# A change to a kernel

A Trainium2 kernel in raw Bass. Each change is traced through the code before it is run; then its result is given, and at the end why.

## The inputs

From the reference program:

~~~python
D_MODEL = 1024
BATCH = 1
SEQ = 256
DEPTH = 2
MIX_WIDTH = D_MODEL
GMLP_WIDTH = MIX_WIDTH // 2
N_GMLP_HEADS = 8
GMLP_HEAD_DIM = GMLP_WIDTH // N_GMLP_HEADS
CHUNK = 128
DIFF_WIDTH = MIX_WIDTH - GMLP_WIDTH
N_DIFF_HEADS = 4
DIFF_V_DIM = DIFF_WIDTH // N_DIFF_HEADS
DIFF_HEAD_DIM = DIFF_V_DIM // 2
BLOCK_Q = 128
IN_WIDTH = 2 * GMLP_WIDTH + 3 * DIFF_WIDTH
D_FF = ((8 * D_MODEL // 3 + 127) // 128) * 128
N_EXPERTS = 8
TOP_K = 2
D_FF_EXPERT = D_FF
N_DENSE = (DEPTH + 1) // 2
N_MOE = DEPTH // 2
N_MOD = 6
EPS = 1e-6
kernel_name = "hybrid_gmlp_diffattn_moe_adaln"
_drawn_inputs = setup_inputs
def setup_inputs(seed: int = 0) -> dict:
    key = jax.random.key(seed)
    ks = jax.random.split(key, 32)
    f32 = jnp.float32
    nrm = lambda k, shape, s: jax.random.normal(k, shape, f32) * s
    D = D_MODEL
    return {
        "x": nrm(ks[0], (BATCH, SEQ, D), 1.0),
        "c": nrm(ks[1], (BATCH, D), 1.0),
        "w_ada": nrm(ks[2], (DEPTH, D, N_MOD * D), 0.5 * D ** -0.5),
        "b_ada": nrm(ks[3], (DEPTH, N_MOD * D), 0.02),
        "norm1_g": 1.0 + nrm(ks[4], (DEPTH, D), 0.02),
        "norm2_g": 1.0 + nrm(ks[5], (DEPTH, D), 0.02),
        "w_in": nrm(ks[6], (DEPTH, D, IN_WIDTH), D ** -0.5),
        "w_out": nrm(ks[7], (DEPTH, MIX_WIDTH, D), MIX_WIDTH ** -0.5),
        "gmlp_vnorm_g": 1.0 + nrm(ks[8], (DEPTH, GMLP_WIDTH), 0.02),
        "gmlp_ws": nrm(ks[9], (DEPTH, N_GMLP_HEADS, CHUNK, CHUNK), CHUNK ** -0.5),
        "gmlp_bs": 1.0 + nrm(ks[10], (DEPTH, N_GMLP_HEADS, CHUNK), 0.1),
        "lam_q1": nrm(ks[11], (DEPTH, DIFF_HEAD_DIM), 0.1),
        "lam_k1": nrm(ks[12], (DEPTH, DIFF_HEAD_DIM), 0.1),
        "lam_q2": nrm(ks[13], (DEPTH, DIFF_HEAD_DIM), 0.1),
        "lam_k2": nrm(ks[14], (DEPTH, DIFF_HEAD_DIM), 0.1),
        "diff_subln_g": 1.0 + nrm(ks[15], (DEPTH, DIFF_V_DIM), 0.02),
        "ffn_w_gate": nrm(ks[16], (N_DENSE, D, D_FF), D ** -0.5),
        "ffn_w_up": nrm(ks[17], (N_DENSE, D, D_FF), D ** -0.5),
        "ffn_w_down": nrm(ks[18], (N_DENSE, D_FF, D), D_FF ** -0.5),
        "w_router": nrm(ks[19], (N_MOE, D, N_EXPERTS), D ** -0.5),
        "moe_w_gate": nrm(ks[20], (N_MOE, N_EXPERTS, D, D_FF_EXPERT), D ** -0.5),
        "moe_w_up": nrm(ks[21], (N_MOE, N_EXPERTS, D, D_FF_EXPERT), D ** -0.5),
        "moe_w_down": nrm(ks[22], (N_MOE, N_EXPERTS, D_FF_EXPERT, D), D_FF_EXPERT ** -0.5),
        "final_g": 1.0 + nrm(ks[23], (D,), 0.02),
    }
def setup_inputs(seed=0):
    import zlib
    import numpy as np
    out = dict(_drawn_inputs(seed))
    spreads = {}
    factors = {'norm1_g': 7.039,
     'norm2_g': 3.762,
     'gmlp_vnorm_g': 8.0,
     'lam_q1': 4.446,
     'lam_k1': 4.929,
     'lam_q2': 6.103,
     'lam_k2': 5.383,
     'diff_subln_g': 25.076,
     'final_g': 8.525}
    for name, (base, spread) in spreads.items():
        noise = np.random.default_rng([zlib.crc32(name.encode()), seed]).standard_normal(out[name].shape)
        drawn = base * np.exp(spread * noise) if base else spread * noise
        out[name] = __import__('jax').numpy.asarray(drawn.astype(out[name].dtype))
    for name, factor in factors.items():
        out[name] = (out[name] * factor).astype(out[name].dtype)
    return out
~~~

## The kernel

This version passes the check below. Parts that the changes do not touch are left out, as marked.

~~~python
import math
from contextlib import ExitStack
import numpy as np
import concourse.bass as bass
from concourse import mybir
from concourse.alu_op_type import AluOpType as ALU
ACT = mybir.ActivationFunctionType
AX = mybir.AxisListType
F32 = mybir.dt.float32
F32R = mybir.dt.float32r
I32 = mybir.dt.int32
U32 = mybir.dt.uint32
P = 128
D = 1024
KT = D // P
SEQ = 256
NT = SEQ // P
# ... lines 18 to 26 left out
NE = 8
# ... lines 28 to 39 left out
SLOTS = 96
ROUNDS_MAX = -(-SEQ // SLOTS)
# ... lines 42 to 102 left out
def trunk(nc, t, out):
# ... lines 104 to 125 left out
    with ctx:
        at = [(nc.sbuf_base + 63) // 64 * 64]
        def sb(name, shape, dt=F32, offset=None):
            size = int(np.prod(shape[1:])) * 4
            size = (size + 31) // 32 * 32
            where = at[0] if offset is None else offset
            assert where + size <= nc.sbuf_usable_end, (name, where + size)
            h = nc.alloc_sbuf_tensor_at(name, shape, dt, offset=where)
            if offset is None:
                at[0] += size
            return h
# ... lines 137 to 145 left out
        ident_r = sb("ident_r", [P, P], F32R)
        ident = ident_r[:, :].bitcast(F32)
        upto = sb("upto", [P, P])
        future = sb("future", [P, P], F32R)
# ... lines 150 to 163 left out
        lam_exp = sb("lam_exp", [P, 2, DEPTH])
        lam = sb("lam", [P, DEPTH])
        w_route = sb("w_route", [P, KT, NE])
        base = at[0]
        hT_hi = sb("hT_hi", [P, KT, SEQ], F32R)
        hT_lo = sb("hT_lo", [P, KT, SEQ], F32R)
        z = sb("z", [P, NT, INW])
        wsT = sb("wsT", [P, NG, P])
        ws_raw = sb("ws_raw", [P, NG, P])
        at_ws = at[0] - NG * P * 4
        aT = sb("aT", [P, 3 * P], offset=at_ws)
        subln = sb("subln", [P, DV])
        gstat = sb("gstat", [P, 4 * NG * NT])
        hstat = sb("hstat", [P, 2, 16])
        vgain = sb("vgain", [P, GW], offset=at_ws + NG * P * 2)
        hT = sb("hT", [P, KT, SEQ], offset=base)
        lam_rows = sb("lam_rows", [P, 4, DEPTH, DH], offset=base + 2 * KT * SEQ * 4 + NT * INW * 4)
        raw_ones = sb("raw_ones", [P, P], offset=base + P * 4)
        raw_future = sb("raw_future", [P, P], offset=base + 2 * P * 4)
        raw_ident = sb("raw_ident", [P, P], offset=base + 3 * P * 4)
        c_rows = sb("c_rows", [KT, P], offset=base + 4 * P * 4)
        bsT = sb("bsT", [P, NG])
        qT = sb("qT", [P, NH, SEQ], offset=at_mod + SH1 * D * 4)
        kT = sb("kT", [P, NH, SEQ], offset=at_mod + SC1 * D * 4)
        vsq = sb("vsq", [P, NT, GW], offset=at_mod + SH1 * D * 4)
        aT_odd = sb("aT_odd", [P, 3 * P], offset=at_mod + SC1 * D * 4)
        def prob(h, m, cols):
            c0 = 3 * CB if h % 2 == 0 else 0
            return z[:, m, c0 + cols.start:c0 + cols.stop]
        zbase = base + 2 * KT * SEQ * 4
        h_tok = sb("h_tok", [P, NT, D], offset=zbase)
        y_scaled = sb("y_scaled", [P, 2, CB], offset=zbase + NT * D * 4)
        y_scaled_end = sb("y_scaled_end", [P, 2, CB], offset=zbase + NT * INW * 4)
        silu_b = sb("silu_b", [P, 2, 2, P], offset=zbase + NT * D * 4)
        o = zbase + NT * D * 4 + 2 * CB * 4
        f_silu = sb("f_silu", [P, NT, FB], offset=o); o += NT * FB * 4
        junk = sb("junk", [P, CB], offset=o - NT * FB * 4)
        f_act = sb("f_act", [P, NT, FB], offset=o); o += NT * FB * 4
        fT_hi = sb("fT_hi", [P, NT, FB], F32R, offset=o); o += NT * FB * 4
        fT_lo = sb("fT_lo", [P, NT, FB], F32R, offset=o); o += NT * FB * 4
        fT_hi_end = sb("fT_hi_end", [P, NT, FB], F32R, offset=zbase + D * 4)
        fT_lo_end = sb("fT_lo_end", [P, NT, FB], F32R, offset=zbase + D * 4 + NT * FB * 4)
        more_hi = sb("more_hi", [P, NB, SUB], F32R, offset=at_mod)
        more_lo = sb("more_lo", [P, 2, SUB], F32R, offset=at_mod + NB * SUB * 4)
        more_lo2 = sb("more_lo2", [P, SUB], F32R, offset=at_ada + 2 * NT * P * 4)
        assert (NB + 2) * SUB <= G2 * D and 2 * NT * P + SUB <= 5 * CB
        o = base
        hg = sb("hg", [P, D], offset=o); o += D * 4
        y_sb = sb("y_sb", [P, D], offset=o); o += D * 4
        put = sb("put", [P, NT * P], offset=o); o += NT * P * 4
        gate_of = sb("gate_of", [P, NT, ROUNDS_MAX * NE], offset=o); o += NT * ROUNDS_MAX * NE * 4
# ... lines 215 to 221 stand in the diff
        mT_lo_end = sb("mT_lo_end", [P, 2 * SLOTS], F32R, offset=o); o += 2 * SLOTS * 4
        assert o <= base + 2 * KT * SEQ * 4
        o = base + 2 * KT * SEQ * 4
        m_htok = sb("m_htok", [P, NT, D], offset=o)
        rows_hi = sb("rows_hi", [P, NT, D], F32R, offset=at_w)
        rows_lo = sb("rows_lo", [P, NT, D], F32R, offset=at_w + NB * SUB * 4)
        y_pairs = [sb(f"y_pairs{a}", [P, 2, D], offset=o + a * NT * D * 4) for a in range(NT)]
        o += NT * D * 4
        r_hT = sb("r_hT", [P, KT, SEQ], offset=o)
        o += NT * D * 4
        hgT_hi = sb("hgT_hi", [P, KT, SLOTS], F32R, offset=o); o += KT * SLOTS * 4
        hgT_lo = sb("hgT_lo", [P, KT, SLOTS], F32R, offset=o); o += KT * SLOTS * 4
        slot_int = sb("slot_int", [P, P], I32, offset=o)
        raw_before = sb("raw_before", [P, P], offset=o + P * 4)
        before = sb("before", [P, P], offset=o + FB * 4)
        m_silu = sb("m_silu", [P, MB], offset=o); o += MB * 4
        m_act = sb("m_act", [P, MB], offset=o); o += MB * 4
        at_mT = at_ada + 2 * NT * P * 4 + SUB * 4
        mT_hi = sb("mT_hi", [P, MB // P * SLOTS], F32R, offset=at_mT)
        mT_lo = sb("mT_lo", [P, MB // P * SLOTS], F32R, offset=at_mT + MB // P * SLOTS * 4)
        assert at_mT + 2 * (MB // P) * SLOTS * 4 <= at_rows
        pick = sb("pick", [P, NT, SLOTS], F32R, offset=at_ada)
        pick_last = sb("pick_last", [P, NT, SLOTS], offset=at_ada + NT * SLOTS * 4)
        slot_of = sb("slot_of", [P, NT, ROUNDS_MAX * NE + 1], offset=o); o += 224
        logit = sb("logit", [P, NT, NE], offset=o); o += 64
        top = sb("top", [P, NT, 8], offset=o); o += 64
        top_i = sb("top_i", [P, NT, 8], U32, offset=o); o += 64
        top_f = sb("top_f", [P, NT, 8], offset=o); o += 64
        gap = sb("gap", [P, NT, 1], offset=o); o += 32
        e2 = sb("e2", [P, NT, 1], offset=o); o += 32
        w12 = sb("w12", [P, NT, 2], offset=o); o += 32
        wsum = sb("wsum", [P, NT, 1], offset=o); o += 32
        hit = sb("hit", [P, NT, 2, NE], offset=o); o += NT * 2 * NE * 4
        mask = sb("mask", [P, NT, NE], offset=o); o += 64
        most = sb("most", [P, ROUNDS_MAX], offset=o); o += 32
        rounds_f = sb("rounds_f", [P, ROUNDS_MAX], offset=o); o += 32
        rounds = sb("rounds", [P, 2], I32, offset=o); o += 32
        slot_no = sb("slot_no", [P, P], offset=at_rows)
        assert o <= nc.sbuf_usable_end, o
        def hi_of(s):
            if s < S_MOE:
                return w_hi[:, s % NB, :]
            b = (s - S_MOE) % NB_MOE
            return more_hi[:, b, :] if b < NB else w_hi[:, (s - NB_MOE) % NB, :]
        def lo_of(s):
            if s < S_MOE:
                return w_lo[:, s % NB, :]
            b = (s - S_MOE) % NB_MOE
            if b < NB:
                return more_lo[:, b, :] if b < 2 else more_lo2[:, :]
            return w_lo[:, (s - NB_MOE) % NB, :]
        h_rows = nc.dram_tensor("h_rows", (SEQ, D), F32, kind="Internal").ap()
        y_rows = nc.dram_tensor("y_rows", (2 * SEQ + SLOTS, D), F32, kind="Internal").ap()
        bank = [ctx.enter_context(nc.psum_tensor(f"bank{i}", [P, 512], F32)) for i in range(8)]
# ... lines 276 to 284 left out
        def score_bank(h, m):
            return bank[3 + 2 * (h % 2) + m]
# ... lines 287 to 455 left out
        def expert_source(e, kind, b, part):
            name = "moe_w_" + kind.split()[0]
            v = t[name][0].rearrange("e (k p) n -> e p k n", p=P)
            if kind == "down":
                k0 = MB // P * b + 2 * part
                v = v[bass.ds(e, 1), :, k0:k0 + 2, :]
            elif kind in ("gate", "up"):
                v = v[bass.ds(e, 1), :, :, MB * b:MB * b + M_WIDTH[b]]
            else:
                v = v[bass.ds(e, 1), :, 4 * part:4 * part + 4, MB * b:MB * b + MB]
# ... lines 466 to 519 left out
        def _(sp):
# ... lines 521 to 542 left out
            def load_expert(e, turn):
                for j, (kind, b, part) in enumerate(EXPERT):
# ... lines 545 to 547 left out
                    sp.wait_ge(split_done, turn * EXPERT_SPLITS + freed(ahead - RING, past))
# ... lines 549 to 556 left out
            n_turns = sp.value_load(rounds[0:1, 0:1], min_val=NE, max_val=ROUNDS_MAX * NE)
            with sp.If(n_turns > NE):
                with sp.Fori(NE, n_turns) as turn:
                    load_expert(turn & (NE - 1), turn)
            for n, (a, half) in enumerate(BY_TILE):
                cols = slice(CB * half, CB * half + CB)
# ... lines 563 to 567 left out
        def _(pool):
# ... lines 569 to 575 left out
            pool.tensor_copy(ident_r[:, :], raw_ident[:, :]).then_inc(ident_done, 1)
# ... lines 577 to 585 left out
            pool.tensor_copy(future[:, :], raw_future[:, :]).then_inc(consts, 1)
# ... lines 587 to 592 left out
            def shift_h(i, dst, piece, quarters=(0, 2)):
                for n in quarters:
                    a, half = BY_HALF[n]
                    pool.wait_ge(h_scaled, 4 * i + n + 1)
                    cols = slice(CB * half, CB * half + CB)
# ... lines 598 to 650 left out
            def gather_tokens(turn):
                pool.wait_ge(idx_done, turn + 1)
                pool.sem_inc(gather_on, 1)
                pool.indirect_dma_start(out=hg[0:SLOTS, :], out_offset=None, in_=h_rows,
                                        in_offset=bass.IndirectOffsetOnAxis(ap=idx[0:SLOTS, 0:1], axis=0))\
                    .then_inc(hg_in, 16)
            def store_output(turn):
                pool.wait_ge(y_out, turn * 2 + 2)
                pool.wait_ge(row_now, turn + 1)
                pool.sem_inc(store_on, 1)
                pool.indirect_dma_start(out=y_rows, out_offset=bass.IndirectOffsetOnAxis(ap=idx[0:SLOTS, 2:3], axis=0),
                                        in_=y_sb[0:SLOTS, :], in_offset=None).then_inc(y_sent, 16)
            pool.dma_start(y_rows[0:2 * SEQ, :].rearrange("(p r) d -> p r d", r=4),
                           y_sb[:, :].unsqueeze(1).to_broadcast([P, 4, D])).then_inc(y_clear, 16)
# ... lines 665 to 668 left out
            n_last = pool.value_load(rounds[0:1, 1:2], min_val=NE - 1, max_val=ROUNDS_MAX * NE - 1)
# ... lines 670 to 682 left out
        def _(act):
            steps = [0]
            def then(ins):
                steps[0] += 1
                ins.then_inc(act_step, 1)
                act.wait_ge(act_step, steps[0])
# ... lines 689 to 700 left out
            def std_of_rows(i, junk):
                for n, (a, half) in enumerate(BY_TILE if i == 0 else BY_HALF):
# ... lines 703 to 706 left out
                    cols = slice(CB * half, CB * half + CB)
# ... lines 708 to 714 left out
            def row_square(i, a, half):
                wait_rows(act, (x_step, x_own), i - 1, a, half)
                cols = slice(CB * half, CB * half + CB)
# ... lines 718 to 787 left out
            act.activation(silu_b[:, :, :, :], silu_c[:, :].rearrange("p (h k) -> p h k", h=2)[:, :, 0:2]
                           .unsqueeze(3).to_broadcast([P, 2, 2, P]), ACT.Copy).then_inc(silu_b_done, 1)
# ... lines 790 to 793 left out
            for layer in range(DEPTH):
# ... lines 795 to 824 left out
                def exponentials(h):
# ... lines 826 to 829 left out
                    for m in range(2):
                        for a in range(NT):
                            cols = slice(0, P) if a == 0 else slice(P, 3 * P)
                            act.activation(prob(h, m, cols), score_bank(h, m)[:, cols], ACT.Exp,
# ... lines 834 to 1011 left out
            def expert_out(turn):
                act.wait_ge(y_free, turn + 1)
                act.wait_ge(split_used, turn * EXPERT_SPLITS + S_MOE)
# ... lines 1015 to 1039 left out
            n_last = act.value_load(rounds[0:1, 1:2], min_val=NE - 1, max_val=ROUNDS_MAX * NE - 1)
            def turn(i, last):
# ... lines 1042 to 1056 left out
                def first_rows_scaled(a):
                    act.wait_ge(yg_in[a], 16)
                    for half in range(2):
                        cols = slice(CB * half, CB * half + CB)
# ... lines 1061 to 1089 left out
            with act.Fori(0, n_last) as i:
                turn(i, False)
            turn(n_last, True)
            std_of_rows(2 * DEPTH, h_tok)
        @blk.vector
        def _(dve):
            steps = [0]
            def then(ins):
                steps[0] += 1
                ins.then_inc(dve_step, 1)
                dve.wait_ge(dve_step, steps[0])
# ... lines 1101 to 1159 left out
            def norm(i, a_piece, b_piece, dst, quarters=range(4)):
                order = BY_HALF if a_piece is not None else BY_TILE
                for n in quarters:
# ... lines 1163 to 1166 left out
                    cols = slice(CB * half, CB * half + CB)
# ... lines 1168 to 1180 left out
            def row_scaled(i, n, a, half, piece, dst):
                cols = slice(CB * half, CB * half + CB)
                wait_rows(dve, (x_step, x_own), i - 1, a, half)
                dve.tensor_tensor(dst[:, a, cols], x[:, a, cols], mod[:, piece, cols], ALU.mult).then_inc(h_scaled, 1)
            def row_norm(i, n, a, half, piece, dst):
# ... lines 1186 to 1188 left out
                cols = slice(CB * half, CB * half + CB)
# ... lines 1190 to 1193 left out
            def row_update(stage, order, n, src, piece):
# ... lines 1195 to 1200 left out
                cols = slice(CB * half, CB * half + CB)
# ... lines 1202 to 1242 left out
            for layer in range(DEPTH):
# ... lines 1244 to 1270 left out
                def mixer_rows():
                    for g in range(2):
                        dve.wait_ge(ws_mm, 2 * layer + g + 1)
                        dve.tensor_tensor(wsT[:, 4 * g:4 * g + 4, :],
                                          bank[4 + g][:, :].rearrange("p (g n) -> p g n", g=4),
                                          upto[:, :].unsqueeze(1).to_broadcast([P, 4, P]), ALU.mult).then_inc(ws_out, 1)
# ... lines 1277 to 1284 left out
                def head_max(h):
                    st = hstat[:, h % 2, :]
                    dve.wait_ge(sc_mm, NH * layer + h + 1)
                    for m in range(2):
                        for a in range(NT):
                            cols = slice(0, P) if a == 0 else slice(P, 3 * P)
                            ins = dve.reduce_max(st[:, 2 * m + a:2 * m + a + 1], score_bank(h, m)[:, cols], AX.X)
# ... lines 1292 to 1294 left out
                def head_maps(h):
# ... lines 1296 to 1298 left out
                    then(dve.tensor_tensor(st[:, 14:16], st[:, 14:16], lam[:, layer:layer + 1].to_broadcast([P, 2]), ALU.mult))
                    parts = [slice(0, P), slice(P, 3 * P)]
# ... lines 1301 to 1378 left out
                def gates_scaled():
                    dve.wait_ge(vrstd_done, layer + 1)
                    for a in range(NT):
                        dve.wait_ge(v_step2, NT * layer + a + 1)
                        vg = z[:, a, GW:2 * GW].rearrange("p (g n) -> p g n", g=NG)
                        dve.tensor_tensor(vg, vg, gstat[:, NG * a:NG * a + NG].unsqueeze(2).to_broadcast([P, NG, GD]),
# ... lines 1385 to 1492 left out
                        if n < 3:
                            dve.wait_ge(down_end, n + 1)
                        else:
                            dve.wait_ge(split_used, S_FFN + EXPERT_SPLITS)
                        row_update(1, BY_TILE, n, bank[n], G2)
                    in_lo(1, 0)
                    down_update(0)
                    down_update(1)
                    row_scaled(2, 0, 0, 0, SC1, h_tok)
                    row_scaled(2, 1, 0, 1, SC1, h_tok)
                    row_norm(2, 0, 0, 0, SH1, h_tok)
                    down_update(2)
                    tile_lo(3, 0, 0)
                    in_lo(1, 1)
                    row_norm(2, 1, 0, 1, SH1, h_tok)
                    down_update(3)
                    tile_lo(3, 0, 1)
                    in_lo(1, 2)
                    row_scaled(2, 2, 1, 0, SC1, h_tok)
                    row_scaled(2, 3, 1, 1, SC1, h_tok)
                    row_norm(2, 2, 1, 0, SH1, h_tok)
                    row_norm(2, 3, 1, 1, SH1, h_tok)
                    tile_lo(3, 1, 0)
                    tile_lo(3, 1, 1)
                else:
                    for n in range(3):
                        out_update(BY_HALF, n)
                    row_scaled(3, 0, 0, 0, SC2, m_htok)
                    row_scaled(3, 1, 0, 1, SC2, m_htok)
                    row_norm(3, 0, 0, 0, SH2, m_htok)
                    out_update(BY_HALF, 3)
                    row_norm(3, 1, 0, 1, SH2, m_htok)
                    row_scaled(3, 2, 1, 0, SC2, m_htok)
                    row_scaled(3, 3, 1, 1, SC2, m_htok)
                    row_norm(3, 2, 1, 0, SH2, m_htok)
                    row_norm(3, 3, 1, 1, SH2, m_htok)
            for a in range(NT):
                dve.wait_ge(rows_hi_done, a + 1)
                dve.tensor_tensor(rows_lo[:, a, :], m_htok[:, a, :], rows_hi[:, a, :].bitcast(F32), ALU.subtract)\
                   .then_inc(rows_lo_done, 1)
            dve.wait_ge(logit_mm, 1)
            then(dve.tensor_copy(logit[:, :, :], bank[5][:, 0:NT * NE].rearrange("p (a e) -> p a e", a=NT)))
            for a in range(NT):
                then(dve.max(top[:, a, :], logit[:, a, :]))
                then(dve.max_index(top_i[:, a, :], top[:, a, :], logit[:, a, :]))
            dve.tensor_tensor(gap[:, :, :], top[:, :, 1:2], top[:, :, 0:1], ALU.subtract).then_inc(gap_done, 1)
            then(dve.tensor_copy(top_f[:, :, :], top_i[:, :, :]))
            dve.wait_ge(consts, 7)
            then(dve.tensor_tensor(hit[:, :, :, :], slot_no[:, 0:NE].unsqueeze(1).unsqueeze(1).to_broadcast([P, NT, 2, NE]),
                                   top_f[:, :, 0:2].unsqueeze(3).to_broadcast([P, NT, 2, NE]), ALU.is_equal))
            dve.tensor_tensor(mask[:, :, :], hit[:, :, 0, :], hit[:, :, 1, :], ALU.add).then_inc(mask_done, 1)
            dve.wait_ge(gexp_done, 1)
            then(dve.tensor_scalar(wsum[:, :, :], e2[:, :, :], 1.0, None, ALU.add))
            then(dve.reciprocal(w12[:, :, 0:1], wsum[:, :, :]))
            then(dve.tensor_tensor(w12[:, :, 1:2], e2[:, :, :], w12[:, :, 0:1], ALU.mult))
            then(dve.memset(rows_of[:, :, ROUNDS_MAX * NE, :], 0.0))
            then(dve.tensor_copy(rows_of[:, :, 0:ROUNDS_MAX * NE, 0],
                                 tok_row[:, 0, :].unsqueeze(2).to_broadcast([P, NT, ROUNDS_MAX * NE])))
            for again in range(ROUNDS_MAX):
                then(dve.tensor_tensor(rows_of[:, :, NE * again:NE * again + NE, 1], hit[:, :, 1, :],
                                       tok_row[:, 1, :].unsqueeze(2).to_broadcast([P, NT, NE]), ALU.add))
            dve.tensor_copy(idx[:, 2:3], tok_row[:, 2, 0:1]).then_inc(row_now, 1)
            dve.wait_ge(mask_done, 1)
            then(dve.memset(slot_of[:, :, ROUNDS_MAX * NE:ROUNDS_MAX * NE + 1], -1.0))
            dve.wait_ge(count_mm, 1)
            then(dve.scalar_tensor_tensor(out=slot_of[:, :, 0:NE],
                                          in0=bank[4][:, 32:32 + NT * NE].rearrange("p (a e) -> p a e", a=NT),
                                          scalar=1.0, in1=mask[:, :, :], op0=ALU.add, op1=ALU.mult))
            then(dve.tensor_scalar(slot_of[:, :, 0:NE], slot_of[:, :, 0:NE], -1.0, None, ALU.add))
            def make_pick(i):
                for a in range(NT):
                    dve.tensor_scalar(pick[:, a, :], slot_no[:, 0:SLOTS], slot_of[:, a, i], None, ALU.is_equal)\
                       .then_inc(pick_done, 1)
            def make_idx(turn):
                dve.wait_ge(idx_mm, turn + 1)
                dve.tensor_copy(idx[0:SLOTS, 0:1], bank[7][0:SLOTS, 0:1]).then_inc(idx_done, 1)
                if not isinstance(turn, int):
                    dve.wait_ge(y_sent, turn * 16)
                    dve.wait_ge(row_next, turn)
                    dve.tensor_copy(idx[0:SLOTS, 2:3], idx[0:SLOTS, 1:2]).then_inc(row_now, 1)
                    dve.wait_ge(row_now, turn + 1)
                dve.tensor_scalar(idx[0:SLOTS, 1:2], bank[7][0:SLOTS, 1:2], tok_row[0:SLOTS, 2, 0:1], None, ALU.add)\
                    .then_inc(row_next, 1)
            def gathered_lo(base):
                for half in range(2):
                    dve.wait_ge(ga_hi, base * 2 + (half + 1))
                    dve.tensor_tensor(hgT_lo[:, 4 * half:4 * half + 4, :],
                                      bank[2 + half][:, 0:4 * SLOTS].rearrange("p (k n) -> p k n", k=4),
                                      hgT_hi[:, 4 * half:4 * half + 4, :].bitcast(F32), ALU.subtract).then_inc(ga_lo, 1)
            make_pick(slice(0, 1))
# ... lines 1583 to 1589 stand in the diff
            for again in range(1, ROUNDS_MAX):
                then(dve.tensor_scalar(rounds_f[:, again:again + 1], most[:, 0:1], float(SLOTS * again), float(NE),
                                       ALU.is_gt, ALU.mult))
            then(dve.tensor_tensor(rounds_f[:, 0:1], rounds_f[:, 1:2], rounds_f[:, 2:3], ALU.add))
            dve.tensor_scalar(rounds[:, 0:1], rounds_f[:, 0:1], float(NE), None, ALU.add).then_inc(rounds_done, 1)
            dve.tensor_scalar(rounds[:, 1:2], rounds_f[:, 0:1], float(NE - 1), None, ALU.add).then_inc(rounds_done, 1)
            def block_lo(i, b, q):
                kind, n, part = block_chunk(b, q)
                if kind == "gate":
                    split_lo(S_MOE + block_split(b, q), taken(n, q), gu_raw(n, q), pairs, i * EXPERT_SPLITS)
                else:
                    split_lo(S_MOE + block_split(b, q), taken(n, part), raw[:, n % RING, part * SUB:(part + 1) * SUB],
                             flat, i * EXPERT_SPLITS)
            def first_lo(i, parts=range(NB)):
                for q in parts:
                    block_lo(i, 0, q)
            dve.wait_ge(pick_mm, 2)
            dve.tensor_copy(hg[0:SLOTS, CB:2 * CB], bank[3][0:SLOTS, :]).then_inc(first_rows, 1)
            first_lo(0, [0])
            make_idx(0)
            dve.wait_ge(ada_out, len(ADA))
            dve.wait_ge(rounds_done, 2)
            n_last = dve.value_load(rounds[0:1, 1:2], min_val=NE - 1, max_val=ROUNDS_MAX * NE - 1)
            gathered_lo(0)
            first_lo(0, [1, 2])
            def turn(i, last):
                splits = i * EXPERT_SPLITS
                blocks = i * MBLK
                def gated(b):
                    w = M_WIDTH[b]
                    dve.wait_ge(m_sl, blocks + (b + 1))
                    dve.wait_ge(split_used, splits + (S_MOE + block_split(b, M_SPLITS[b] - 1) + 1))
                    dve.tensor_tensor(m_act[0:SLOTS, 0:w], m_silu[0:SLOTS, 0:w], up_bank(b), ALU.mult).then_inc(m_ac, 1)
                def hidden_lo(b):
                    end = b // (MBLK - 1)
                    cols = M_WIDTH[b] // P * SLOTS
                    dve.wait_ge(m_th, blocks + (b + 1))
                    dve.tensor_tensor((mT_lo, mT_lo_end)[end][:, :], bank[6][:, 0:cols],
                                      (mT_hi, mT_hi_end)[end][:, :].bitcast(F32), ALU.subtract).then_inc(m_tl, 1)
                def down_lo(b, c):
                    n, part = down_chunk(b, c)
                    split_lo(S_MOE + block_down(b, c), taken(n, part), down_raw(n, part), flat, splits)
                for b in range(MBLK):
                    for q in range(M_SPLITS[b]):
                        if b or q >= NB:
                            block_lo(i, b, q)
                        if b and q == GATED_AFTER[b]:
                            gated(b - 1)
                        if (b, q) == (0, 3) and not last:
                            make_pick(bass.ds(i + 1, 1))
                        if (b, q) == (1, 1) and last:
# ... lines 1641 to 1657 left out
            def weighted_pick(i):
# ... lines 1659 to 1662 left out
                for again in range(1, ROUNDS_MAX):
                    then(dve.tensor_copy(gate_of[:, :, NE * again:NE * again + NE], gate_of[:, :, 0:NE]))
                for a in range(NT):
                    dve.tensor_scalar(pick_last[:, a, :], slot_no[:, 0:SLOTS], slot_of[:, a, bass.ds(i, 1)],
                                      gate_of[:, a, bass.ds(i, 1)], ALU.is_equal, ALU.mult).then_inc(last_pick, 1)
            def mix_quarter(n):
                a, half = BY_TILE[n]
                cols = slice(CB * half, CB * half + CB)
# ... lines 1671 to 1679 left out
            with dve.Fori(0, n_last) as i:
                turn(i, False)
            turn(n_last, True)
            dve.wait_ge(y_sent, n_last * 16 + 16)
            for half in range(2):
# ... lines 1685 to 1688 left out
                cols = slice(CB * half, CB * half + CB)
# ... lines 1690 to 1699 left out
        def _(pe):
# ... lines 1701 to 1728 left out
                ada_no[0] += 1
                layer, j = ADA[i]
                pe.wait_ge(split_done, taken(WHERE[("ada", layer, j, 1)], 1))
                pe.wait_ge(ada_out, i - (1 if ADA[i] == SUM_AFTER_FFN[1] else 0))
                pe.matmul(sum_bank(i)[:, :], ones_r[:, :].bitcast(F32), ada_acc[:, i % 2, :], start=True, stop=True)\
                  .then_inc(ada_mm, 1)
            def keep_warm(n, b=7):
                for _ in range(n):
                    pe.matmul(bank[b][:, :].rearrange("p (g n) -> p g n", g=4), ones_r[:, :],
                              ones_r[:, :].unsqueeze(1).to_broadcast([P, 4, P]), start=True, stop=True)
            def transposes(i, half, src, ready):
                for a in range(NT):
                    ready(a)
                    for k in range(4):
                        last = pe.transpose(tr_bank(i, half, a)[:, P * k:P * k + P], src(a, 4 * half + k), ident[:, :])
                    last.then_inc(tr_mm, 1)
            def h_transposes(i, norm_no, half):
                transposes(i, half, lambda a, k: h_tok[:, a, P * k:P * k + P],
                           lambda a: wait_quarter(pe, (h_done, h_own), norm_no, 2 * half + a))
            def tile_turned(i, a, half):
                wait_rows(pe, (h_done, h_own), i - 1, a, half)
                for k in range(4):
                    last = pe.transpose(tr_bank(i, half, a)[:, P * k:P * k + P],
                                        h_tok[:, a, P * (4 * half + k):P * (4 * half + k) + P], ident[:, :])
                last.then_inc(tr_mm, 1)
            def turned(layer, part):
                for a in range(NT):
                    for h in range(NH):
                        c0 = 2 * GW + NH * DV * part + DV * h
                        last = pe.transpose(qk_bank(part, a)[:, P * h:P * h + P], z[:, a, c0:c0 + DV], ident[:, :])
                    last.then_inc(qk_mm, 1)
            pe.wait_ge(ident_done, 1)
            pe.wait_ge(first_in, 16)
            pe.transpose(bank[6][:, 0:KT], c_rows[:, :], ident[0:KT, 0:KT]).then_inc(c_mm, 1)
            pe.wait_ge(consts, 4)
            pe.wait_ge(silu_b_done, 1)
            for n in range(4):
                for half in range(2):
                    if (n, half) == (3, 1):
                        h_transposes(0, 0, 0)
                    ada_first(n, half)
            for layer in range(DEPTH):
                if layer:
                    ada_sum()
                    tile_turned(3, 0, 0)
                    ada_sum()
                def scores(h):
                    for a in range(NT):
                        for m in range(2):
                            dst = score_bank(h, m)
                            cols = slice(0, P) if a == 0 else slice(P, 3 * P)
# ... lines 1780 to 1790 stand in the diff
                    if h:
                        pe.wait_ge(at_out, NH * layer + h)
                    for i in range(3):
                        last = pe.transpose(bank[7][:, P * i:P * i + P], prob(h, 0, slice(P * i, P * i + P)), ident[:, :])
                    last.then_inc(at_mm, 1)
                def head_values(h):
                    pe.wait_ge(at_out, NH * layer + h + 1)
                    pe.wait_ge(v_out, NT * (layer + 1))
                    v0 = 2 * GW + 2 * NH * DV + DV * h
                    pe.wait_ge(g_out, NT * (layer + 1))
                    if h:
                        pe.wait_ge(o_out, NT * (NH * layer + h))
                    turned_map = (aT, aT_odd)[h % 2]
                    pe.matmul(bank[1][:, 0:DV], turned_map[:, 0:P], z[:, 0, v0:v0 + DV], start=True, stop=True)
                    pe.matmul(bank[1][:, DV:2 * DV], turned_map[:, P:2 * P], z[:, 0, v0:v0 + DV], start=True, stop=False)
                    pe.matmul(bank[1][:, DV:2 * DV], turned_map[:, 2 * P:3 * P], z[:, 1, v0:v0 + DV],
                              start=False, stop=True).then_inc(o_mm, 1)
                def mixer_turned():
                    pe.wait_ge(mixer_in, 48 * (layer + 1))
                    for half in range(2):
                        for g in range(4):
                            last = pe.transpose(bank[4 + half][:, P * g:P * g + P], ws_raw[:, 4 * half + g, :], ident[:, :])
                        last.then_inc(ws_mm, 1)
                def bank_free(t, a):
                    done = (q_out, k_out, v_out, g_out)
                    if a == 0 and t >= 2:
                        pe.wait_ge(done[t - 2], NT * (layer + 1))
                    if a == 1 and t >= 1:
                        pe.wait_ge(done[t - 1], NT * layer + 1)
                def heads_turned(pair):
                    pe.wait_ge(ob_done, NT * (NH * layer + 2 * pair + 2))
                    for kk in range(2):
                        for a in range(NT):
                            c0 = 2 * GW + P * (2 * pair + kk)
                            last = pe.transpose(bank[4 + pair][:, SEQ * kk + P * a:SEQ * kk + P * a + P],
                                                z[:, a, c0:c0 + P], ident[:, :])
                    last.then_inc(tr_mm, 1)
                def direct(t, sub, a, kk):
                    n = WHERE[("in", 0, IN_ORDER[t], sub // 2)]
                    k = 2 * sub + kk
                    c0 = CB * (k % 4)
                    return pe.matmul(in_bank(t, a)[:, :], hT[:, k, P * a:P * a + P], raw[:, n % RING, c0:c0 + CB],
                                     start=(k == 0), stop=(k == KT - 1))
                def split_piece(piece, t, sub, a, rows=None):
                    s = S_IN[layer] + piece
                    pe.wait_ge(split_done, taken(WHERE[("in", layer, IN_ORDER[t], sub // 2)], sub % 2))
                    products = []
                    for kk in range(2):
                        k = 2 * sub + kk
                        cols = slice(CB * kk, CB * kk + CB)
                        products.append((in_bank(t, a)[:, :], hT_hi[:, k, P * a:P * a + P],
# ... lines 1842 to 1934 left out
                def out_piece(piece, tiles=range(NT), rows=None):
# ... lines 1936 to 1943 left out
                    for a in tiles:
                        for kk in range(2):
                            k = 4 * half + 2 * q + kk
                            cols = slice(CB * kk, CB * kk + CB)
# ... lines 1948 to 1990 left out
                if layer == 0:
# ... lines 1992 to 2025 left out
                    for b in range(NBLK + 1):
# ... lines 2027 to 2039 left out
                        if b:
                            pe.wait_ge(fT_lo_done, b)
                            def down_piece(c, a, half):
                                s = S_FFN + down_split(b - 1, c)
                                pe.wait_ge(split_done, taken(WHERE[("down", 0, b - 1, 0)], c))
                                cols = slice(CB * half, CB * half + CB)
                                return three(bank[2 * a + half][:, :],
                                             (fT_hi, fT_hi_end)[b // NBLK][:, a, P * c:P * c + P],
                                             (fT_lo, fT_lo_end)[b // NBLK][:, a, P * c:P * c + P],
                                             hi_of(s)[:, cols], lo_of(s)[:, cols],
                                             b == 1 and c == 0, b == NBLK and c == 1)
                            if b < NBLK:
                                for c in range(2):
                                    for a in range(NT):
                                        for half in range(2):
                                            last = down_piece(c, a, half)
                                    last.then_inc(split_used, 1)
                                    if b == NBLK - 1 and c == 0:
                                        hidden_turned(b)
                            else:
                                for a, half in BY_TILE[:3]:
                                    down_piece(0, a, half)
                                    down_piece(1, a, half).then_inc(down_end, 1)
                                down_piece(0, 1, 1).then_inc(split_used, 1)
                                down_piece(1, 1, 1).then_inc(split_used, 1)
            ada_sum()
            pe.wait_ge(route_in, 16)
            def router_turned(a, half):
                wait_rows(pe, (h_done, h_own), 3, a, half)
                for k in range(4):
                    last = pe.transpose(bank[2 * a + half][:, P * k:P * k + P],
                                        m_htok[:, a, P * (4 * half + k):P * (4 * half + k) + P], ident[:, :])
                last.then_inc(r_mm, 1)
            def router_logits(a, half):
                pe.wait_ge(r_out, 2 * a + half + 1)
                for k in range(4 * half, 4 * half + 4):
                    last = pe.matmul(bank[4][0:NE, P * a:P * a + P], w_route[:, k, :], r_hT[:, k, P * a:P * a + P],
                                     start=(k == 0), stop=(k == KT - 1))
                return last
            router_turned(0, 0)
            router_turned(0, 1)
            router_logits(0, 0)
            router_turned(1, 0)
            router_turned(1, 1)
            router_logits(0, 1)
            router_logits(1, 0)
            router_logits(1, 1).then_inc(logitT_mm, 1)
            pe.wait_ge(logitT_out, 1)
            for a in range(NT):
                last = pe.transpose(bank[5][:, NE * a:NE * a + NE], logitT[:, P * a:P * a + P], ident[0:NE, 0:NE])
            last.then_inc(logit_mm, 1)
            ada_sum()
            keep_warm(WARM_MASK, 6)
            pe.wait_ge(mask_done, 1)
            pe.matmul(bank[4][:, 32:32 + NE], before[:, :], mask[:, 0, :], start=True, stop=True)
            pe.matmul(bank[4][:, 40:40 + NE], ones_r[:, :].bitcast(F32), mask[:, 0, :], start=True, stop=False)
            pe.matmul(bank[4][:, 40:40 + NE], before[:, :], mask[:, 1, :], start=False, stop=True).then_inc(count_mm, 1)
            pe.matmul(bank[5][:, 64:64 + NE], ones_r[:, :].bitcast(F32), mask[:, 0, :], start=True, stop=False)
            pe.matmul(bank[5][:, 64:64 + NE], ones_r[:, :].bitcast(F32), mask[:, 1, :], start=False, stop=True).then_inc(total_mm, 1)
            keep_warm(WARM_PICK, 6)
# ... lines 2100 to 2106 stand in the diff
                if not isinstance(turn, int):
                    pe.wait_ge(hg_in, turn * 16)
                for half in range(2):
                    for k in range(4):
                        last = pe.transpose(bank[2 + half][:, SLOTS * k:SLOTS * k + SLOTS],
                                            hg[0:SLOTS, P * (4 * half + k):P * (4 * half + k) + P],
                                            ident[0:SLOTS, 0:SLOTS])
                    last.then_inc(ga_mm, 1)
            pe.wait_ge(rows_lo_done, NT)
            pe.wait_ge(pick_done, 2)
            for half in range(2):
                cols = slice(CB * half, CB * half + CB)
                for a in range(NT):
                    pe.matmul(bank[2 + half][0:SLOTS, :], pick[:, a, :], rows_hi[:, a, cols], start=(a == 0), stop=False)
                    last = pe.matmul(bank[2 + half][0:SLOTS, :], pick[:, a, :], rows_lo[:, a, cols],
                                     start=False, stop=(a == NT - 1))
                last.then_inc(pick_mm, 1)
            pe.wait_ge(row_no_done, 1)
            pe.wait_ge(ada_out, len(ADA))
            token_numbers(0)
            keep_warm(WARM_WAIT, 6)
            pe.wait_ge(first_rows, 2)
            gathered(0)
            pe.wait_ge(rounds_done, 2)
            n_last = pe.value_load(rounds[0:1, 1:2], min_val=NE - 1, max_val=ROUNDS_MAX * NE - 1)
            def turn(i, final):
                splits = i * EXPERT_SPLITS
                blocks = i * MBLK
                def hidden_turned(b):
                    pe.wait_ge(m_ac, blocks + (b + 1))
                    for c in range(M_WIDTH[b] // P):
                        last = pe.transpose(bank[6][:, SLOTS * c:SLOTS * c + SLOTS], m_act[0:SLOTS, P * c:P * c + P],
                                            ident[0:SLOTS, 0:SLOTS])
                    last.then_inc(m_tm, 1)
                def block_products(b, q):
                    s = S_MOE + block_split(b, q)
                    products = []
                    for kk in range(2):
                        if b == MBLK - 1:
                            k = 2 * q + kk
                            dst = bank[2][0:SLOTS, :].rearrange("p (g n) -> p g n", g=2)
                            wh = hi_of(s).rearrange("p (g k n) -> p g k n", g=2, k=2)[:, :, kk, :]
                            wl = lo_of(s).rearrange("p (g k n) -> p g k n", g=2, k=2)[:, :, kk, :]
                        else:
                            k = 2 * (q % 4) + kk
                            dst = (gate_bank, up_bank)[q // 4](b)
                            wh = hi_of(s)[:, CB * kk:CB * kk + CB]
                            wl = lo_of(s)[:, CB * kk:CB * kk + CB]
                        products.append((dst, hgT_hi[:, k, :], hgT_lo[:, k, :], wh, wl, k == 0, k == KT - 1))
                    return products
                for b in range(MBLK + 1):
# ... lines 2158 to 2181 left out
                    if b == MBLK and final:
# ... lines 2183 to 2186 left out
                        for half in range(2):
                            products = []
                            for c in range(2):
                                s = S_MOE + block_down(b - 1, c)
                                cols = slice(CB * half, CB * half + CB)
# ... lines 2192 to 2200 left out
                    elif b:
                        pe.wait_ge(m_th, blocks + b)
                        for c in range(M_WIDTH[b - 1] // P):
# ... lines 2204 to 2207 left out
                            for half in range(2):
                                cols = slice(CB * half, CB * half + CB)
# ... lines 2210 to 2222 left out
            with pe.Fori(0, n_last) as i:
                turn(i, False)
            turn(n_last, True)
# ... lines 2226 to 2246 left out
~~~

## The check

Each version is built for the chip and then run in the instruction-level simulator with its race detector on. The run must end, and the outputs must be finite and agree with the reference within bounds. A version can fail by a data race, a semaphore race, a deadlock, NaN or inf, wrong values, a read of memory that it has not written, or a refusal by the build. The simulator fills memory that was never written with NaN and refuses most reads of bytes that still belong to an earlier tile. The race detector takes semaphore waits and drains, with what follows from them, as order. Queue order serves between TensorE's matmuls and transposes, except in the row-tile case below; on another engine it does not order a compute instruction's write after an earlier compute instruction's read, whatever the distance. It also counts as data races, when nothing orders them, two engines on one PSUM bank and 32-partition quadrant, reads included; two matmuls from different row tiles of one tiling mode into one bank and quadrant; and two Pool instructions in which different Q7 cores both read or both write the same 16 partitions, the cores being counted from each operand's start partition. A wait on an engine's compute instruction covers its earlier compute instructions. Most reads of SBUF or PSUM bytes last written under another tensor's name are refused, padding included.

## Change 1, to the kernel above

~~~diff
--- before.py
+++ after.py
@@ -215,7 +215,7 @@
         logitT = sb("logitT", [NE, SEQ], offset=o); o += SEQ * 4
         tok_int = sb("tok_int", [P, 3, NT], I32, offset=o); o += 32
         tok_row = sb("tok_row", [P, 3, NT], offset=o); o += 32
-        rows_of = sb("rows_of", [P, NT, ROUNDS_MAX * NE + 1, 2], offset=o); o += NT * (ROUNDS_MAX * NE + 1) * 8
+        rows_of = sb("rows_of", [P, NT, ROUNDS_MAX * NE + 1, 2], F32R, offset=o); o += NT * (ROUNDS_MAX * NE + 1) * 8
         o = (o + 31) // 32 * 32
         idx = sb("idx", [P, 3], U32, offset=o); o += 32
         mT_hi_end = sb("mT_hi_end", [P, 2 * SLOTS], F32R, offset=o); o += 2 * SLOTS * 4
@@ -1583,7 +1583,7 @@
             for again in range(1, ROUNDS_MAX):
                 then(dve.tensor_scalar(slot_of[:, :, NE * again:NE * again + NE], slot_of[:, :, 0:NE],
                                        -1.0 * SLOTS * again, None, ALU.add))
-            dve.tensor_tensor(rows_of[:, :, 0:ROUNDS_MAX * NE, 1], rows_of[:, :, 0:ROUNDS_MAX * NE, 1],
+            dve.tensor_tensor(rows_of[:, :, 0:ROUNDS_MAX * NE, 1], rows_of[:, :, 0:ROUNDS_MAX * NE, 1].bitcast(F32),
                               slot_of[:, :, 0:ROUNDS_MAX * NE], ALU.subtract).then_inc(row_no_done, 1)
             dve.wait_ge(total_mm, 1)
             then(dve.reduce_max(most[:, 0:1], bank[5][:, 64:64 + NE], AX.X))
@@ -1780,11 +1780,10 @@
                             rows = slice(DH * m, DH * m + DH)
                             pe.matmul(dst[:, cols], qT[rows, h, P * a:P * a + P], kT[rows, h, 0:P * (a + 1)],
                                       start=(a == 0), stop=False, skip_group_check=True)
-                    for a in range(NT):
-                        for m in range(2):
-                            cols = slice(P * 2 * a, P * 2 * a + P)
-                            last = pe.matmul(score_bank(h, m)[:, cols], ident_r[:, :], future[:, :],
-                                             start=False, stop=True, skip_group_check=True)
+                    for m in range(2):
+                        ends = score_bank(h, m)[:, :].rearrange("p (a n) -> p a n", a=NT)[:, :, 0:P]
+                        last = pe.matmul(ends, ident_r[:, :], future[:, :].unsqueeze(1).to_broadcast([P, NT, P]),
+                                         start=False, stop=True, skip_group_check=True)
                     last.then_inc(sc_mm, 1)
                 def head_map(h):
                     pe.wait_ge(a_done, NH * layer + h + 1)
@@ -2100,7 +2099,7 @@
             def token_numbers(turn):
                 pe.wait_ge(pick_done, turn * 2 + 2)
                 for a in range(NT):
-                    last = pe.matmul(bank[7][0:SLOTS, 0:2], pick[:, a, :].bitcast(F32), rows_of[:, a, turn, :] if isinstance(turn, int) else rows_of[:, a, bass.ds(turn, 1), :].rearrange("p o c -> p (o c)"),
+                    last = pe.matmul(bank[7][0:SLOTS, 0:2], pick[:, a, :], rows_of[:, a, turn, :] if isinstance(turn, int) else rows_of[:, a, bass.ds(turn, 1), :].rearrange("p o c -> p (o c)"),
                                      start=(a == 0), stop=(a == NT - 1))
                 last.then_inc(idx_mm, 1)
             def gathered(turn):
~~~

### Trace

1. The hunks, in order.
 - Hunk 1 gives `rows_of` the dtype F32R. Shape `[P, NT, 25, 2]`, offset and size (2 * 25 * 8 = 400 bytes) stay.
 - Hunk 2 reads `rows_of[:, :, 0:24, 1]` through `.bitcast(F32)` in the in-place subtract that increments `row_no_done`.
 - Hunk 3 replaces four mask matmuls per head by two, one for each `score_bank(h, m)`, with a strided two-block output and a broadcast `future`. `sc_mm` is involved.
 - Hunk 4 drops `.bitcast(F32)` from `pick[:, a, :]` in `token_numbers`, which writes `bank[7][0:SLOTS, 0:2]` and increments `idx_mm`.

2. Layout after hunk 1. NT = 2, ROUNDS_MAX = ceil(256/96) = 3, so the third dimension is 3 * 8 + 1 = 25. An F32R element takes 4 bytes, and `sb` computes `prod * 4` in any case. The later offsets do not move, and the 32-byte rounding before `idx` is unchanged. No space question arises.

3. Who writes `rows_of` before its first matmul read?
 - `dve.memset(rows_of[:, :, ROUNDS_MAX * NE, :], 0.0)` fills index 24.
 - `dve.tensor_copy(rows_of[:, :, 0:ROUNDS_MAX * NE, 0], ...)` fills column 0 of indices 0..23.
 - Three `tensor_tensor(... ALU.add)` fill column 1 of 0..7, 8..15 and 16..23.
 - The subtract of hunk 2 rewrites column 1 of 0..23.
 All carry the same tensor name, and all now have an F32R output, so an F32R consumer gets operands produced in that dtype. Each of the first five is wrapped in `then`, which waits on `dve_step`, so the subtract is ordered behind them.

4. Is `memset` into an F32R view legal? The printed constants `ident_r` and `future` are made in F32 (`raw_ident`, `raw_future`) and then copied into the F32R tensor, so no printed line sets an F32R tensor by memset. That leaves a real doubt about the builder. The value is 0.0, whose bit pattern needs no rounding. The Trainium skill does not say that a memset has a restriction on this dtype. The doubt stays as risk; nothing printed turns it into a refusal.

5. Is the bitcast in hunk 2 sound? It is a 4-byte view of the same tensor with the same strides: step 2 elements from pair to pair, 24 elements, two `a` rows. Input and output walk the same addresses elementwise, as before. `slot_of` is F32, so both inputs are F32 and the output is F32R. The form matches `rows_hi[:, a, :].bitcast(F32)` used as an input elsewhere.

6. Does the reduced format lose integers? Column 0 holds a value from `tok_row[:, 0, :]`, used as a gather index into the 256 rows of `h_rows`. Column 1 holds `hit + tok_row[:, 1, :] - slot_of`; after the matmul `tok_row[0:SLOTS, 2, 0:1]` is added to make a row of `y_rows`, which has 2 * 256 + 96 = 608 rows. The lines that fill `tok_row` are left out. The final index lies in 0..607, and a selected slot lies in 0..95. If the third constant is the spare row 512 + slot, column 1 is 2t + hit - 512 - slot, between about -607 and -1 for selected entries. Unselected ones can carry a `slot_of` down to -1 - 192 = -193, still under 1024 in size. The kernel's hi/lo splits show that F32R drops low mantissa bits, but integers of ten bits need very few. `pick` is 0 or 1. At most one token matches a slot, so the sum is one product plus zeros, and it is exact.

7. Dtypes and shapes in hunk 4. Stationary `pick[:, a, :]` is `[128, 96]` F32R, already used so with `rows_hi`. Moving is `rows_of[:, a, turn, :]`, `[128, 2]` F32R, contiguous, starting at (25a + turn) * 8 bytes. Before, both were F32; now both are F32R, with no mixed pair. The output is two fp32 columns of `bank[7]`, partitions 0..95. The dynamic form `rows_of[:, a, bass.ds(turn, 1), :].rearrange("p o c -> p (o c)")` gives the same `[128, 2]`; indices go up to 23, and index 24 is covered by the memset.

8. Accumulation in hunk 4: a = 0 has start, a = 1 has stop, in one bank and the same rows. The F32R width flag does not matter, as the second matmul covers the same region. `idx_mm` is still incremented once a turn, on the last matmul. `make_idx` waits `idx_mm >= turn + 1`.

9. Is `rows_of` ordered before `token_numbers(0)`? `pe.wait_ge(row_no_done, 1)` stands before it. The increment sits on the subtract, the last writer, and the earlier writers were waited for through `then`. `pe.wait_ge(pick_done, turn * 2 + 2)` covers `pick`. No wait was removed.

10. Hunk 3 addresses. Old output columns: a = 0 gives 0:128, a = 1 gives 256:384. New: 512 columns viewed as (2, 256), then `[:, :, 0:P]`, gives 0..127 and 256..383. These are equal. The score columns are 0:128 for a = 0 and 128:384 for a = 1 (keys 0..255), so the diagonal block for a = 1 is 256:384. The mask falls where it did, and columns 384..511 are not written.

11. Hunk 3 operands. `future[:, :].unsqueeze(1).to_broadcast([P, NT, P])` has 256 moving columns, below 512, and the same form as `keep_warm`. Output `[128, 2, 128]` stays in one 2 KiB bank. Inner runs are 128 contiguous fp32 values, and both operands are F32R.

12. Do the bits accumulate rather than overwrite? For each bank, the a = 0 score matmul has start and clears the bank's bits in all four quadrants, then sets columns 0:128. The a = 1 matmul has start=False, finds the bits of 128:384 clear, overwrites and sets them. The mask matmul with start=False then adds at both blocks. By the Trainium skill's PSUM page the decision is made per column, so a strided output adds only at its columns. Each block gets exactly one mask addition, as before.

13. Could the mask matmul conflict with the score matmuls from 64-row tiles (`rows = slice(DH * m, DH * m + DH)`)? Its contraction is all 128 rows, as the old one's was. The old order ended with bank m=1; the new one does m=0, then m=1. The TensorE page says matmuls start and complete in program order. Bank m=0 receives from rows 0..63 only before the mask, and bank m=1 from rows 64..127 only. No two different row tiles of one tiling mode enter one bank.

14. Semaphore in hunk 3: `last` is the m = 1 matmul, with one increment of `sc_mm` per head. `head_max` waits `NH * layer + h + 1`: 1 for the first head, 8 for layer 1's last. A wait on the last TensorE instruction covers the m = 0 one.

15. Weighing. Masks, columns, bits, counts and orders all agree with the former code, and the index integers survive the narrower format. The riskiest new access is the F32R `memset` of index 24, followed by the F32R matmul reading `rows_of`. For order, `pe.wait_ge(row_no_done, 1)` closes the read; for dtype, every writer has an F32R output. A refusal of that memset is the only remaining way to fail, and the printed lines do not establish it. The forecast is a pass with that reservation.

Verdict before the run: it passes the check (chance of passing: 62 in 100).

### Result

The version was refused by the build.

~~~text
AssertionError: memset: ap has dtype dt.float32r, which MEMSET cannot write (the compiler back end fails NEFF generation with NCC_IXCG864, an ISA check); memset a float32 bitcast of the access pattern instead, ap.bitcast(dt.float32), which fills it with the constant's float32 bits (a float32r matmul truncates the low 12 mantissa bits of whatever the tile holds)
  line 2243, in kernel: trunk(nc, tensors, out)
  line 1094, in trunk: @blk.vector
  line 1548, in _: then(dve.memset(rows_of[:, :, ROUNDS_MAX * NE, :], 0.0))
~~~

## Trying a fix

Step 4 of the trace named this fault as a doubt. Line 1548's `memset` of `rows_of[:, :, ROUNDS_MAX * NE, :]`, index 24, became dt.float32r through hunk 1, and MEMSET cannot write that dtype. The repair needs a float32 view there; `rows_of` must remain F32R for hunk 4.

~~~diff
--- before.py
+++ after.py
@@ -1546,5 +1546,5 @@
             then(dve.reciprocal(w12[:, :, 0:1], wsum[:, :, :]))
             then(dve.tensor_tensor(w12[:, :, 1:2], e2[:, :, :], w12[:, :, 0:1], ALU.mult))
-            then(dve.memset(rows_of[:, :, ROUNDS_MAX * NE, :], 0.0))
+            then(dve.memset(rows_of[:, :, ROUNDS_MAX * NE, :].bitcast(F32), 0.0))
             then(dve.tensor_copy(rows_of[:, :, 0:ROUNDS_MAX * NE, 0],
                                  tok_row[:, 0, :].unsqueeze(2).to_broadcast([P, NT, ROUNDS_MAX * NE])))
~~~

The bitcast gives `memset` a float32 output over the same bytes, and 0.0 survives truncation unchanged. The `then` order, tensor name and offsets stay. The index integers stay below 1024 in size, so losing 12 low mantissa bits costs nothing. The remaining risk is a second refusal hidden behind the first, in the F32R matmul with two moving columns or the strided mask output of hunk 3; both look regular, so a pass is likely. Chance of passing: 86 in 100.

The patched version passed the check.

The run confirms that a float32 view is accepted at that `memset` and that the patched version passes; it was not run on a chip. The patch cures the fault for the check, adds no order and gives up no part of the change. The forecast's "The index integers stay below 1024 in size" rests on left-out lines that fill `tok_row`, so it is a guess. No run tested hunk 3 or hunk 4 alone.

## Why change 1 failed

The deciding rule comes from the build's message: a memset may not have a float32r access pattern as its output, and a float32 bitcast of that pattern is the accepted form. Before the change the same `memset` line was protected because `rows_of` was F32 by the default of `sb`. The zero it writes has the same bits in either view.

On a chip. The build refuses this version, so no program exists and nothing reaches a chip.

The trace in hindsight. Step 4 found the place and asked the right question, then left it as "nothing printed turns it into a refusal". Step 15 named it again as the only remaining way to fail and still forecast a pass. Step 4's own evidence gave reason for more weight: `ident_r` and `future` are filled by copies such as `pool.tensor_copy(future[:, :], raw_future[:, :])`. Step 3 reasoned that all writers "now have an F32R output" and so serve an F32R consumer, which treated the memset like the copies and arithmetic around it; step 15 repeated this for the dtype question. Step 6's bound of about -607 for column 1 rests on a guessed third constant of `tok_row` and is not established; the pass of the patched version shows only that the outputs stayed within the check's bounds.

To carry over. When a tensor is redeclared as float32r, list every instruction that writes it, unchanged lines included, and check each opcode against that dtype: a memset cannot write a float32r access pattern, and a float32 bitcast of its operand cures that, while the tensor copies and tensor-tensor writes here needed no bitcast.
